# A change to a kernel

A Trainium2 kernel in Tile. Each change is traced through the code before it is run; then its result is given, and at the end why.

## The inputs

From the reference program:

~~~python
D_MODEL = 1024
BATCH = 1
SEQ = 256
DEPTH = 1
N_META = 16
EPS = 1e-6
D_HY = 512
HY_GROUPS = 8
HY_SHORT = 3
HY_EMB = 33
HY_BANDS = (HY_EMB - 1) // 2
HY_FFN = 64
HY_TARGET = 1e-2
HY_DECAY_HI = 0.3
HY_DECAY_LO = 1.5
D_RG = 1024
RG_HEADS = 8
RG_HEAD_DIM = D_RG // RG_HEADS
RG_CONV = 4
RG_C = 8.0
PEER_HEADS = 8
N_KEYS = 128
N_EXPERTS = N_KEYS * N_KEYS
D_KEY = 256
D_HALF = D_KEY // 2
PEER_TOPK = 16
PEER_CHUNK = 16
D_IN = 3 * D_HY + 2 * D_RG + 2 * D_MODEL
DEPTH_2 = 2
N_A = DEPTH_2 // 2
N_B = DEPTH_2 - N_A
HEAD_DIM = 64
CHUNK = 128
N_SG = 12
SG_WIDTH = N_SG * HEAD_DIM
DIL_PAIRS = ((128, 1), (512, 4), (2048, 16))
HEADS_PER_DIL = 4
N_DIL_HEADS = HEADS_PER_DIL * len(DIL_PAIRS)
DIL_Q_WIDTH = N_DIL_HEADS * HEAD_DIM
DIL_OUT_WIDTH = HEADS_PER_DIL * HEAD_DIM
N_MEM = 256
MEM_HEADS = 4
MEM_WIDTH = MEM_HEADS * HEAD_DIM
N_EXPERTS_2 = 16
N_EXPERT_GROUPS = 4
EXPERTS_PER_GROUP = N_EXPERTS_2 // N_EXPERT_GROUPS
TOP_K = 2
D_EXPERT = 1024
MOE_BLOCK = 128
def setup_inputs(seed=0):
    out = dict(first_inputs(seed))
    for name, value in second_inputs(seed + 1).items():
        if name != "x":
            out[name + "_2"] = value
    return out
def setup_inputs(seed=0):
    import zlib
    import numpy as np
    out = dict(_drawn_inputs(seed))
    spreads = {}
    factors = {'rg_gate_b': 4.338, 'sg_ln_g_2': 8.0, 'sg_ln_b_2': 8.0, 'hy_freq': 2.734}
    for name, (base, spread) in spreads.items():
        noise = np.random.default_rng([zlib.crc32(name.encode()), seed]).standard_normal(out[name].shape)
        drawn = base * np.exp(spread * noise) if base else spread * noise
        out[name] = __import__('jax').numpy.asarray(drawn.astype(out[name].dtype))
    for name, factor in factors.items():
        out[name] = (out[name] * factor).astype(out[name].dtype)
    return out
~~~

## The kernel

This version passes the check below. Parts that the changes do not touch are left out, as marked.

~~~python
import math
from contextlib import ExitStack
import numpy as np
import concourse.bass as bass
import concourse.tile as tile
from concourse import mybir
F32 = mybir.dt.float32
F32R = mybir.dt.float32r
I32 = mybir.dt.int32
U32 = mybir.dt.uint32
AF = mybir.ActivationFunctionType
ALU = mybir.AluOpType
AX = mybir.AxisListType
PSUM = bass.MemoryType.PSUM
P = 128
D = 1024
T = 256
L = 272
# ... lines 19 to 21 left out
LN_EPS = 1e-5
# ... lines 23 to 25 left out
RING_B = 4
XGB = 6
CST = 1360
ALPHA = 4.0 ** 0.25
SG = 768
NE = 16
CAP = 64
# ... lines 33 to 42 left out
def _tables():
# ... lines 44 to 58 left out
    tt = np.linspace(0.0, 1.0, L, dtype=np.float32)[:, None]
# ... lines 60 to 68 left out
    rel = (P + q[:, None] - np.arange(2 * P)[None, :])
    msk = [np.where((rel >= 0) & (rel % dil == 0) & (rel <= win), 0.0, -1e30) for win, dil in ((128, 1), (512, 4), (2048, 16))]
# ... lines 71 to 74 left out
def prep(inp):
# ... lines 76 to 80 left out
    parts = [("g_mix", i["g_mix"]), ("b_gate", i["b_gate"]), ("hcw", i["hy_conv_w"]), ("hcb", i["hy_conv_b"]),
             ("skip", i["hy_skip"]), ("rcw", i["rg_conv_w"]), ("rcb", i["rg_conv_b"]), ("rgb", i["rg_gate_b"]),
             ("lam", i["rg_lambda"])]
    off, cols = 0, []
# ... lines 85 to 109 left out
    a["w_in_a"] = _chunks(i["w_in_a_2"][0])
    a["w_out_a"] = _chunks(i["w_out_a_2"][0])
    a["sgwT"] = c2(i["sg_w_2"][0].transpose(2, 0, 1).reshape(P, 12 * P))
    a["sg_bT"] = c2(i["sg_b_2"][0].T)
    a["sg_ln_g"] = i["sg_ln_g_2"][0]
    a["sg_ln_b"] = i["sg_ln_b_2"][0]
    a["w_in_b"] = _chunks(i["w_in_b_2"][0])
    a["w_out_b"] = _chunks(i["w_out_b_2"][0], 512)
    a["w_k"] = _chunks(i["w_k_shared_2"])
# ... lines 119 to 121 left out
    a["w_router"] = c2(i["w_router_2"].reshape(8, P, 16).transpose(1, 0, 2))
    a["b_router"] = i["b_router_2"]
# ... lines 124 to 126 left out
    a["c_id"] = np.eye(P, dtype=np.float32)
    return a
class K:
    def __init__(self, tc, a, ctx):
        self.tc, self.nc, self.a = tc, tc.nc, a
        nc = self.nc
        self.cst = ctx.enter_context(tc.tile_pool(name="cst", bufs=1))
        self.rings = [(ctx.enter_context(tc.tile_pool(name="ringa", bufs=RING_A)), RING_A)]
        self.turn = 0
        self.ident = self.cst.tile([P, P], F32, name="ident")
# ... lines 137 to 144 stand in the diff
        self.rings.append((ctx.enter_context(self.tc.tile_pool(name="ringb", bufs=RING_B)), RING_B))
        self.parts(ctx, 3)
        c = ctx.enter_context(self.tc.tile_pool(name="pack", bufs=1)).tile([P, CST], F32, name="cpack")
        self.nc.scalar.dma_start(c, self.a["c_pack"])
        self.le = c[:, 0:128]
        self.lt = c[:, 128:256]
        self.rel = c[:, 256:512]
        self.msk = c[:, 512:1280].rearrange("p (g n) -> p g n", g=3)
        self.w16 = c[:, 1280:1296]
        self.iota = c[:, 1296:1360]
    def parts(self, ctx, bufs):
        self.hl = ctx.enter_context(self.tc.tile_pool(name="hl", bufs=bufs))
    def slot(self):
        n = self.turn % sum(b for _, b in self.rings)
        self.turn += 1
        for pool, b in self.rings:
            if n < b:
                return pool.tile([P, 2048], F32, name="w")
            n -= b
    def load(self, ap, w=2048, parts=1):
        t = self.slot()
        v = t[:, :w] if parts == 1 else t.rearrange("p (k f) -> p k f", k=parts)
        self.nc.sync.dma_start(v, ap)
        return t
    def load_rows(self, *rows):
        t = self.slot()
        out = []
        for n, r in enumerate(rows):
            v = t[:, n * D:n * D + r.shape[0]]
            self.nc.sync.dma_start(v, bass.AP(tensor=r.tensor, offset=r.offset, ap=[[0, P], [1, r.shape[0]]]))
            out.append(v)
        return out
    def split(self, w):
        hi = self.hl.tile([P, 2048], F32R, name="hi")
        self.nc.scalar.activation(hi, w, AF.Copy)
        return hi, self.rest(w, hi, self.hl.tile([P, 2048], F32R, name="lo"))
    def rest(self, w, hi, lo):
        self.nc.vector.tensor_tensor(out=lo, in0=w, in1=hi.bitcast(F32), op=ALU.subtract)
        return lo
    def load_split(self, ap, k=8):
        hi, lo = self.split(self.load(ap))
# ... lines 186 to 191 stand in the diff
        mm(ps, lhs[0], rhs[1], start=False, stop=False)
        mm(ps, lhs[1], rhs[0], start=False, stop=stop)
def mixing(k, pool_h):
    tc, nc, a, ident = k.tc, k.nc, k.a, k.ident
    es = ExitStack()
    k.ps = es.enter_context(tc.tile_pool(name="ps", bufs=8, space=PSUM))
    pa = es.enter_context(tc.tile_pool(name="pa", bufs=1))
    nv = a["vecs"].shape[1]
    vecs = pa.tile([P, nv], F32, name="vecs")
# ... lines 201 to 204 left out
    k.parts(es, 2)
# ... lines 206 to 209 left out
    ph = eh.enter_context(tc.tile_pool(name="phy", bufs=1))
# ... lines 211 to 214 left out
    with tc.tile_pool(name="pf", bufs=1) as pf:
# ... lines 216 to 236 left out
        rstd = pf.tile([P, L], F32, name="rstd")
# ... lines 238 to 256 left out
        h1 = pf.tile([64, L], F32, name="h1")
        h2 = pf.tile([65, L], F32, name="h2")
        nc.vector.memset(h2[64:65, :], 1.0)
        p1 = k.bank()
# ... lines 261 to 285 left out
    ph = eh.enter_context(tc.tile_pool(name="phx", bufs=1))
# ... lines 287 to 294 left out
        ps = k.bank()
# ... lines 296 to 300 left out
        ps = proj(ct)
        nc.scalar.activation(out, ps, AF.Identity, bias=vec("hcb", ct), scale=vec("hcw", 12 + ct))
# ... lines 303 to 307 left out
        ps = proj(12 + ct)
# ... lines 309 to 337 left out
    prc = tc.tile_pool(name="pr", bufs=1)
    pr = prc.__enter__()
# ... lines 340 to 384 left out
    for i, (t0, n) in enumerate(TT3):
        pt = k.bank()
# ... lines 387 to 391 left out
    for j, (f0, fn) in enumerate(FT3):
# ... lines 393 to 398 left out
        t1 = ph.tile([P, 512], F32, name="t1")
        t2 = ph.tile([P, 512], F32, name="t2")
# ... lines 401 to 407 left out
        ps = k.bank()
# ... lines 409 to 423 left out
        ps = proj(20 + ct, NM)
# ... lines 425 to 434 left out
        ps = proj(28 + ct, NM)
# ... lines 436 to 457 left out
    h1 = [pool_h.tile([P, D], F32, name=f"h1_{i}") for i in range(2)]
# ... lines 459 to 473 left out
    nc.scalar.activation(out, x, AF.Square, accum_out=ss)
    nc.scalar.activation(ss, ss, AF.Sqrt, bias=k.eps6, scale=1.0 / D)
    nc.vector.reciprocal(ss, ss)
    nc.vector.scalar_tensor_tensor(out=out, in0=x, scalar=ss, in1=g_row, op0=ALU.mult, op1=ALU.mult)
def bcast_row(k, pool, ap, n, name, bufs=None):
    t = pool.tile([P, n], F32, name=name, **({"bufs": bufs} if bufs else {}))
    k.nc.scalar.dma_start(t, bass.AP(tensor=ap.tensor, offset=ap.offset, ap=[[0, P], [1, n]]))
    return t
def transpose_rows(k, src, hi, lo, tiles=(0, 1)):
    nc = k.nc
    for i in tiles:
        for q in range(2):
            ps = k.bank()
            for j in range(4):
                nc.tensor.transpose(ps[:, j * P:(j + 1) * P], src[i][:, (q * 4 + j) * P:(q * 4 + j + 1) * P], k.ident)
            p3 = ps.rearrange("p (j t) -> p j t", j=4)
            o = (slice(None), slice(q * 4, q * 4 + 4), slice(i * P, (i + 1) * P))
            nc.scalar.activation(hi[o], p3, AF.Copy)
            if lo is not None:
                k.rest(p3, hi[o], lo[o])
def peer(k, h1, X0, fill=None):
    tc, nc, a = k.tc, k.nc, k.a
    HK = 8
    es = ExitStack()
    pp = es.enter_context(tc.tile_pool(name="pp", bufs=1))
    k.parts(es, 2)
    sm = es.enter_context(tc.tile_pool(name="sm", bufs=2))
    gu = es.enter_context(tc.tile_pool(name="gu", bufs=8))
    accp = es.enter_context(tc.tile_pool(name="acc", bufs=1, space=PSUM))
    k.ps = es.enter_context(tc.tile_pool(name="ps", bufs=4, space=PSUM))
# ... lines 504 to 507 left out
    xT = [pp.tile([P, 8, T], F32R, name=f"xT{s}") for s in range(2)]
    transpose_rows(k, xn, *xT)
    kT = pp.tile([P, 16, P], F32, name="kT")
    nc.scalar.dma_start(kT.rearrange("p c n -> p (c n)"), a["keysT"])
    io16 = pp.tile([P, 16, 16], F32, name="io16")
    nc.gpsimd.iota(io16, pattern=[[0, 16], [1, 16]], base=0, channel_multiplier=0,
                   allow_small_or_imprecise_dtypes=True)
# ... lines 515 to 554 left out
        nc.scalar.activation(g, cs, AF.Exp, bias=nm, accum_out=l)
# ... lines 556 to 558 left out
    def query(h):
        w = k.load_split(a["wq"][h])
        qT = sm.tile([P, 2, T], F32, name="qT")
# ... lines 562 to 566 left out
        for i in range(2):
# ... lines 568 to 571 left out
            sc = sm.tile([P, 256], F32, name="sc")
# ... lines 573 to 575 left out
    def gather(tab, h, i, kk, name):
        r = gu.tile([P, D], F32, name=name)
        nc.gpsimd.indirect_dma_start(out=r, out_offset=None, in_=tab,
                                     in_offset=bass.IndirectOffsetOnAxis(ap=idx[h, i][:, kk:kk + 1], axis=0))
        return r
    def ups(h, i):
        S = sm.tile([P, 16], F32, name="S")
        for kk in range(16):
            r = gather(a["peer_u"], h, i, kk, "ru")
            nc.vector.scalar_tensor_tensor(out=r, in0=r, scalar=1.0, in1=xn[i], op0=ALU.mult, op1=ALU.mult,
                                           accum_out=S[:, kk:kk + 1])
# ... lines 587 to 590 left out
    acc = [accp.tile([P, D], F32, name=f"acc{i}") for i in range(2)]
    def downs(h, i):
        A = act.pop((h, i))
        for kk in range(16):
            r = gather(a["peer_v"], h, i, kk, "rv")
            dg = sm.tile([P, P], F32, name="dg", bufs=4)
            nc.scalar.activation(dg, k.ident, AF.Copy, scale=A[:, kk:kk + 1])
# ... lines 598 to 601 left out
    g_fin = bcast_row(k, pp, a["g_final"], D, "g_fin")
    def finish(i):
        z = gu.tile([P, D], F32, name="ru")
        nc.vector.tensor_add(z, h1[i], acc[i])
        rms_rows(k, sm, z, g_fin, X0[i])
    prev = None
    for n, (h, i) in enumerate(seq):
        if i == 0:
            query(h)
        elif h == 0 and fill is not None:
            fill()
        ups(h, i)
        if prev is not None:
            downs(*prev)
            if prev[0] == HK - 1:
                finish(prev[1])
        prev = (h, i)
# ... lines 619 to 635 stand in the diff
    wk = k.load_split(a["wmk"][layer])
    for c in range(2):
        ps = k.bank()
        for j in range(8):
            k.mm3(ps[:, :256], [x[:, j, c * P:(c + 1) * P] for x in wk], [x[:, j, :] for x in memT], j == 0, j == 7)
        nc.vector.tensor_copy(mkT[:, c, :], ps[:, :256])
    wv = k.load_split(a["wmv"][layer])
    for c in range(2):
        ps = k.bank()
# ... lines 645 to 759 stand in the diff
    transpose_rows(k, X, *xT)
    def projT(name, c, dst, j0):
        w = k.load_split(a[name][c])
        for q in range(2):
            ps = k.bank()
            for j in range(8):
                k.mm3(ps[:, :T], [x[:, j, q * P:(q + 1) * P] for x in w], [x[:, j, :] for x in xT], j == 0, j == 7)
            nc.scalar.activation(dst[:, j0 + q, :], ps[:, :T], AF.Copy)
    qT = p1.tile([P, 6, T], F32, name="qT")
# ... lines 769 to 846 stand in the diff
        return o
    def tt(x, y, op):
# ... lines 849 to 898 stand in the diff
    gt = rt.tile([P, 2, NE], F32, name="gt")
    key = rt.tile([P, 2, NE], F32, name="key")
    most = rt.tile([P, 1], I32, name="most")
# ... lines 902 to 922 stand in the diff
    xgp = es.enter_context(tc.tile_pool(name="xg", bufs=XGB))
    sm = es.enter_context(tc.tile_pool(name="msm", bufs=2))
    psm = es.enter_context(tc.tile_pool(name="psm", bufs=1, space=PSUM))
    es.enter_context(tc.manual_schedule(engines=ENGINES))
    def bank(n):
        return psm.tile([P, 512], F32, name=n)
    XG, GP, ACT, AT, GT = {}, {}, {}, {}, {}
    def dispatch(q, j, name="pt"):
        es = range(q * 4, q * 4 + 4)
        if j == 0:
            for e in es:
                XG[e] = xgp.tile([P, 8, 2, CAP], F32R, name="xg")
        ps = bank(name)
# ... lines 936 to 951 stand in the diff
        for kind, ee, c in (("g", e, 0), ("u", e, 0), ("d", e - 1, 0), ("g", e, 1), ("d", e - 1, 1), ("u", e, 1)):
            if 0 <= ee < NE:
                seq += [(kind, ee, c, r) for r in range(2)]
    names = {"g": "w_gate", "u": "w_up", "d": "w_down"}
    parts, psum, todo = {}, {}, {}
    def prepare(n):
        if n >= len(seq):
            return
        kind, e, c, r = seq[n]
        w = k.load(a[names[kind]][layer, e, r * 512:(r + 1) * 512, c * 512:(c + 1) * 512].rearrange(
            "(k p) f -> p k f", p=P), parts=4)
        parts[n] = k.split(w)
    def later(n, f, *args):
        todo.setdefault(n, []).append((f, args))
    def multiply(n):
# ... lines 967 to 969 left out
        ps = psum[kind, e, c]
        hi, lo = parts.pop(n)
        for j in range(4):
            jj = r * 4 + j
            lhs = (AT[e][:, jj] if kind == "d" else XG[e][:, jj]).rearrange("p s c -> p (s c)")
            for s, part in enumerate((hi, lo)):
                nc.tensor.matmul(ps, lhs, part[:, j * 512:(j + 1) * 512],
                                 start=r == 0 and j == 0 and s == 0, stop=r == 1 and j == 3 and s == 1)
    def halves(ps):
        t = sm.tile([64, 512], F32, name="ht")
        nc.scalar.activation(t, ps[64:128, :], AF.Copy)
# ... lines 981 to 983 left out
    G = {}
    def gate_sum(e, c):
        G[e, c] = halves(psum.pop(("g", e, c)))
    def gate_act(e, c):
        nc.scalar.activation(G[e, c], G[e, c], AF.Silu)
    def up(e, c):
        if c == 0:
            ACT[e] = sm.tile([64, D], F32, name="act", bufs=1)
        u = halves(psum.pop(("u", e, c)))
        nc.gpsimd.tensor_mul(ACT[e][:, c * 512:(c + 1) * 512], G.pop((e, c)), u)
    def turn(e):
        act = ACT.pop(e)
        pt = bank("pt")
        for j in range(8):
            nc.tensor.transpose(pt[:, j * 64:(j + 1) * 64], act[:, j * P:(j + 1) * P], k.ident[:64, :64])
        AT[e] = sm.tile([P, 8, 2, CAP], F32R, name="aT", bufs=1)
        p3 = pt.rearrange("p (j c) -> p j c", j=8)
        nc.scalar.activation(AT[e][:, :, 0, :], p3, AF.Copy)
        nc.vector.tensor_tensor(out=AT[e][:, :, 1, :], in0=p3, in1=AT[e][:, :, 0, :].bitcast(F32), op=ALU.subtract)
# ... lines 1003 to 1013 left out
    def combine(e, c):
        o = O.pop((e, c))
        for i in range(2):
            nc.tensor.matmul(y[i][:, c * 512:(c + 1) * 512], GT[e][:, i * P:(i + 1) * P], o,
                             start=e == 0, stop=e == NE - 1)
    for j in range(8):
        dispatch(0, j, ("pt", "pg", "pu", "pd")[j % 4])
    for n in range(AHEAD):
        prepare(n)
    for n, (kind, e, c, r) in enumerate(seq):
        prepare(n + AHEAD)
        multiply(n)
        if r:
            if kind == "g":
# ... lines 1028 to 1031 left out
                if c == 0 and e:
                    later(n, turn, e - 1)
                if c:
                    later(n + 1, turn_gates, e)
            elif kind == "u":
                later(n, up, e, c)
                if e == NE - 1 and c:
                    later(n, turn, e)
# ... lines 1040 to 1042 left out
        if e % 4 == 2 and e // 4 + 1 < NE // 4 and kind != "d":
            later(n, dispatch, e // 4 + 1, "gu".index(kind) * 2 + c * 4 + r)
        for f, args in todo.pop(n, []):
            f(*args)
    for n in sorted(todo):
        for f, args in todo[n]:
            f(*args)
    g, b = k.load_rows(a["ln2_g"][layer], a["ln2_b"][layer])
    es.close()
    z = es0.enter_context(tc.tile_pool(name="mz", bufs=1)).tile([P, 2, D], F32, name="z")
    for i in range(2):
        nc.vector.scalar_tensor_tensor(out=z[:, i], in0=X[i], scalar=ALPHA, in1=y[i], op0=ALU.mult, op1=ALU.add)
# ... lines 1055 to 1061 stand in the diff
    n = nc.values_load(most[0:1, 0:1], min_val=0, max_val=T)
    with tc.If(n > OVC), ExitStack() as es:
        p1 = es.enter_context(tc.tile_pool(name="ov", bufs=1))
        k.ps = es.enter_context(tc.tile_pool(name="ovps", bufs=2, space=PSUM))
        xT = p1.tile([P, 8, T], F32, name="xT")
        transpose_rows(k, X, xT, None)
        gov = p1.tile([P, 2, NE], F32, name="gov")
        far = p1.tile([P, 2, NE], F32, name="far")
        nc.vector.scalar_tensor_tensor(out=gov, in0=key, scalar=float(OVC), in1=gt, op0=ALU.is_ge, op1=ALU.mult)
        nc.vector.tensor_scalar(far, key, 999.0, None, op0=ALU.is_lt)
        nc.vector.tensor_mul(gov, gov, far)
        act = [p1.tile([P, D], F32, name=f"act{i}") for i in range(2)]
        aT = p1.tile([P, 8, T], F32, name="aT")
        sg = p1.tile([P, 512], F32, name="sg")
        w = [p1.tile([P, 8, 512], F32, name=f"w{i}") for i in range(2)]
        with tc.For_i(0, NE, 1) as e:
            def half(name, c, dst):
                src = a[name][layer, bass.ds(e, 1), :, c * 512:(c + 1) * 512]
                nc.sync.dma_start(dst, src.rearrange("e (k p) f -> p (e k) f", p=P))
# ... lines 1081 to 1085 left out
            for c in range(2):
                half("w_gate", c, w[0])
                half("w_up", c, w[1])
                for i in range(2):
                    nc.scalar.activation(sg, product(xT, w[0], i), AF.Silu)
                    nc.vector.scalar_tensor_tensor(out=act[i][:, c * 512:(c + 1) * 512], in0=sg,
                                                   scalar=gov[:, i, bass.ds(e, 1)], in1=product(xT, w[1], i),
# ... lines 1093 to 1099 left out
def emit(tc, a, out):
    with ExitStack() as ctx:
        k = K(tc, a, ctx)
        nc = k.nc
        px = ctx.enter_context(tc.tile_pool(name="px", bufs=1))
        X = mixing(k, px)
        pk = ctx.enter_context(tc.tile_pool(name="mkv", bufs=1))
        def memory(layer):
            mkT = pk.tile([P, 2, 256], F32, name="mkT")
            mv = pk.tile([P, 2, 256], F32, name="mv")
            mem_kv(k, layer, mkT, mv)
            kv.append((mkT, mv))
# ... lines 1112 to 1121 stand in the diff
    import concourse.bacc as _bacc
    from concourse.bass_utils import run_bass_kernel_spmd as _run
    arrays = prep(inputs)
    nc = _bacc.Bacc("TRN2", target_bir_lowering=False, num_devices=1)
    a = {}
    for n, v in arrays.items():
        arrays[n] = v = np.ascontiguousarray(v)
        a[n] = nc.dram_tensor(n, v.shape, mybir.dt.from_np(v.dtype), kind="ExternalInput").ap()
    out = nc.dram_tensor("out", (T, D), F32, kind="ExternalOutput").ap()
# ... lines 1131 to 1133 left out
    return r.results[0]["out"].reshape(1, T, D)
~~~

## The check

Each version is built for the chip and then run in the instruction-level simulator with its race detector on. The run must end, and the outputs must be finite and agree with the reference within bounds. A version can fail by a data race, a semaphore race, a deadlock, NaN or inf, wrong values, a read of memory that it has not written, or a refusal by the build. The simulator fills memory that was never written with NaN and refuses most reads of bytes that still belong to an earlier tile. Tile gives a tile its slot at its first write; tiles of one tag take their slots in the order in which the code first writes them, while other ready work may be reordered; a deadlock over slots is found when the kernel is built.

## Change 1, to the kernel above

~~~diff
--- before.py
+++ after.py
@@ -137,8 +137,8 @@
         nc.scalar.dma_start(self.ident, a["c_id"])
         self.eps6 = self.cst.tile([P, 1], F32, name="eps6")
         nc.vector.memset(self.eps6, EPS)
-        self.eps5 = self.cst.tile([P, 1], F32, name="eps5")
-        nc.vector.memset(self.eps5, LN_EPS)
+        self.mhalf = self.cst.tile([P, 1], F32, name="mhalf")
+        nc.vector.memset(self.mhalf, -0.5)
         self.ones = self.cst.tile([P, P], F32, name="ones")
         nc.vector.memset(self.ones, 1.0)
     def grow(self, ctx):
@@ -186,6 +186,13 @@
         return [x.rearrange("p (k c) -> p k c", k=k) for x in (hi, lo)]
     def bank(self):
         return self.ps.tile([P, 512], F32, name="bank")
+    def wide(self):
+        return self.ps.tile([P, 1024], F32, name="wide", bufs=2)
+    def rsqrt(self, pool, v, eps):
+        r = pool.tile([P, 1], F32, name="rstd")
+        self.nc.gpsimd.tensor_scalar(r, v, eps, None, op0=ALU.add)
+        self.nc.gpsimd.tensor_tensor(out=r, in0=r, in1=self.mhalf, op=ALU.pow)
+        return r
     def mm3(self, ps, lhs, rhs, start, stop):
         mm = self.nc.tensor.matmul
         mm(ps, lhs[0], rhs[0], start=start, stop=False)
@@ -619,17 +626,17 @@
     downs(*prev)
     finish(1)
     es.close()
-def layer_norm_rows(k, pool, x, g_row, b_row, out, n=D):
+def layer_norm_rows(k, pool, x, st, g_row, b_row, out, n=D, step=512):
     nc = k.nc
-    mu = pool.tile([P, 1], F32, name="mu")
-    va = pool.tile([P, 1], F32, name="va")
-    nc.vector.tensor_reduce(out=mu, in_=x, axis=AX.X, op=ALU.add)
-    nc.vector.tensor_scalar(mu, mu, -1.0 / n, None, op0=ALU.mult)
-    nc.scalar.activation(out, x, AF.Square, bias=mu, accum_out=va)
-    nc.scalar.activation(va, va, AF.Sqrt, bias=k.eps5, scale=1.0 / n)
-    nc.vector.reciprocal(va, va)
-    nc.vector.scalar_tensor_tensor(out=out, in0=x, scalar=mu, in1=g_row, op0=ALU.add, op1=ALU.mult)
-    nc.vector.scalar_tensor_tensor(out=out, in0=out, scalar=va, in1=b_row, op0=ALU.mult, op1=ALU.add)
+    mv = pool.tile([P, 2], F32, name="mv")
+    nc.vector.bn_aggr(mv, st)
+    r = k.rsqrt(pool, mv[:, 1:2], LN_EPS)
+    for c in range(0, n, step):
+        o = x[:, c:c + step]
+        nc.vector.scalar_tensor_tensor(out=o, in0=o, scalar=mv[:, 0:1], in1=g_row[:, c:c + step],
+                                       op0=ALU.subtract, op1=ALU.mult)
+        nc.vector.scalar_tensor_tensor(out=out[:, c:c + step], in0=o, scalar=r, in1=b_row[:, c:c + step],
+                                       op0=ALU.mult, op1=ALU.add)
 def mem_kv(k, layer, mkT, mv):
     nc, a = k.nc, k.a
     memT = k.load_split(a["memT"])
@@ -645,115 +652,151 @@
         for j in range(8):
             k.mm3(ps[:, :256], [x[:, j, c * P:(c + 1) * P] for x in memT], [x[:, j, :] for x in wv], j == 0, j == 7)
         nc.scalar.activation(mv[:, c, :], ps[:, :256], AF.Copy)
-def softmax_rows(k, pool, s, out, scale=1.0):
-    nc = k.nc
-    m = pool.tile([P, 1], F32, name="smx_m")
-    l = pool.tile([P, 1], F32, name="smx_l")
-    nc.vector.tensor_reduce(out=m, in_=s, axis=AX.X, op=ALU.max)
-    nc.vector.tensor_scalar(m, m, -scale, None, op0=ALU.mult)
-    nc.scalar.activation(out, s, AF.Exp, bias=m, scale=scale, accum_out=l)
-    nc.vector.reciprocal(l, l)
-    nc.vector.tensor_scalar(out, out, l, None, op0=ALU.mult)
-def mem_attention(k, pool, qmT, mkT, mv, moT):
-    nc = k.nc
-    for h in range(4):
-        c, o = h // 2, (h % 2) * 64
-        pT = pool.tile([P, 2, T], F32, name="mpT")
-        for i in range(2):
-            ps = k.bank()
-            nc.tensor.matmul(ps[:, :256], qmT[o:o + 64, c, i * P:(i + 1) * P], mkT[o:o + 64, c, :],
+class MemAttention:
+    def __init__(self, k, pool, qmT, mkT, mv, moT):
+        self.k, self.pool, self.qmT, self.mkT, self.mv, self.moT = k, pool, qmT, mkT, mv, moT
+        self.pr = {}
+    def weights(self, i):
+        k, nc, pool = self.k, self.k.nc, self.pool
+        ps = k.wide().rearrange("p (h n) -> p h n", h=4)
+        for h in range(4):
+            c, o = h % 2, h // 2 * 64
+            nc.tensor.matmul(ps[:, h, :], self.qmT[o:o + 64, c, i * P:(i + 1) * P], self.mkT[o:o + 64, c, :],
                              start=True, stop=True)
-            pr = pool.tile([P, 256], F32, name="mpr")
-            softmax_rows(k, pool, ps[:, :256], pr, 0.125)
-            pt = k.bank()
+        m = pool.tile([P, 4], F32, name="mam", bufs=1)
+        l = pool.tile([P, 4], F32, name="mal", bufs=1)
+        nc.vector.tensor_reduce(out=m, in_=ps, axis=AX.X, op=ALU.max)
+        nc.vector.tensor_scalar(m, m, -0.125, None, op0=ALU.mult)
+        pr = pool.tile([P, 4, 256], F32, name="mpr", bufs=2)
+        for h in range(4):
+            nc.scalar.activation(pr[:, h, :], ps[:, h, :], AF.Exp, bias=m[:, h:h + 1], scale=0.125,
+                                 accum_out=l[:, h:h + 1])
+        nc.vector.reciprocal(l, l)
+        nc.gpsimd.tensor_tensor(out=pr, in0=pr, in1=l[:, :, None].to_broadcast([P, 4, 256]), op=ALU.mult)
+        self.pr[i] = pr
+    def mix(self, i):
+        k, nc, pool = self.k, self.k.nc, self.pool
+        pr = self.pr.pop(i)
+        pt = k.wide().rearrange("p (h m t) -> p h m t", h=4, m=2)
+        for h in range(4):
             for m in range(2):
-                nc.tensor.transpose(pt[:, m * P:(m + 1) * P], pr[:, m * P:(m + 1) * P], k.ident)
-            nc.scalar.activation(pT[:, :, i * P:(i + 1) * P], pt[:, :256].rearrange("p (m t) -> p m t", m=2), AF.Copy)
+                nc.tensor.transpose(pt[:, h, m, :], pr[:, h, m * P:(m + 1) * P], k.ident)
+        pT = pool.tile([P, 4, 2, P], F32, name="mpT", bufs=1)
+        nc.scalar.activation(pT[:, 0:2], pt[:, 0:2], AF.Copy)
+        nc.vector.tensor_copy(pT[:, 2:4], pt[:, 2:4])
         po = k.bank()
-        for m in range(2):
-            nc.tensor.matmul(po[o:o + 64, :256], mv[:, m, h * 64:(h + 1) * 64], pT[:, m, :], start=m == 0, stop=m == 1)
-        nc.scalar.activation(moT[0][o:o + 64, c, :], po[o:o + 64, :256], AF.Copy)
-        k.rest(po[o:o + 64, :256], moT[0][o:o + 64, c, :], moT[1][o:o + 64, c, :])
-def out_proj_ln(k, pool, name, cat, nk, x, layer, out):
+        for h in range(4):
+            c, o = h % 2, h // 2 * 64
+            for m in range(2):
+                nc.tensor.matmul(po[o:o + 64, c * P:(c + 1) * P], self.mv[:, m, c * P + o:c * P + o + 64], pT[:, h, m, :],
+                                 start=m == 0, stop=m == 1)
+        po = po[:, :2 * P].rearrange("p (c t) -> p c t", c=2)
+        o = (slice(None), slice(None), slice(i * P, (i + 1) * P))
+        nc.scalar.activation(self.moT[0][o], po, AF.Copy)
+        k.rest(po, self.moT[0][o], self.moT[1][o])
+def out_proj_ln(k, pool, name, cat, nk, X, layer):
     nc, a = k.nc, k.a
     n = 2048 // nk
-    z = k.slot()
+    st = [pool.tile([P, D // 256, 6], F32, name=f"st{i}") for i in range(2)]
     for c in range(D // n):
         w = k.load_split(a[name][c], nk)
         for i in range(2):
             ps = k.bank()
-            for j in range(nk):
-                k.mm3(ps[:, :n], [x[:, i * P:(i + 1) * P] for x in cat[j]], [x[:, j, :] for x in w],
-                      j == 0, j == nk - 1)
-            nc.vector.scalar_tensor_tensor(out=z[:, i * D + c * n:i * D + (c + 1) * n], in0=x[i][:, c * n:(c + 1) * n],
-                                           scalar=ALPHA, in1=ps[:, :n], op0=ALU.mult, op1=ALU.add)
+            for m, (j, parts) in enumerate(cat):
+                k.mm3(ps[:, :n], [x[:, i * P:(i + 1) * P] for x in parts], [x[:, j, :] for x in w],
+                      m == 0, m == nk - 1)
+            z = X[i][:, c * n:(c + 1) * n]
+            nc.vector.scalar_tensor_tensor(out=z, in0=z, scalar=ALPHA, in1=ps[:, :n], op0=ALU.mult, op1=ALU.add)
+            for q in range(n // 256):
+                nc.vector.bn_stats(st[i][:, c * n // 256 + q, :], z[:, q * 256:(q + 1) * 256])
     g, b = k.load_rows(a["ln1_g"][layer], a["ln1_b"][layer])
     for i in range(2):
-        layer_norm_rows(k, pool, z[:, i * D:(i + 1) * D], g, b, out[i])
-def layer_a(k, X, out, mkT, mv):
+        layer_norm_rows(k, pool, X[i], st[i], g, b, X[i])
+def layer_a(k, X, mkT, mv):
     tc, nc, a = k.tc, k.nc, k.a
     es = ExitStack()
-    k.ps = es.enter_context(tc.tile_pool(name="ps", bufs=8, space=PSUM))
+    k.ps = es.enter_context(tc.tile_pool(name="ps", bufs=4, space=PSUM))
     p1 = es.enter_context(tc.tile_pool(name="la", bufs=1))
     sm = es.enter_context(tc.tile_pool(name="lasm", bufs=2))
-    sgw = k.load(a["sgwT"], 1536).rearrange("p (g n) -> p g n", n=P)
-    wT = p1.tile([P, 12, P], F32, name="wT")
-    nc.vector.tensor_tensor(out=wT, in0=sgw[:, :12, :], in1=k.le[:, None, :].to_broadcast([P, 12, P]), op=ALU.mult)
-    sgb = p1.tile([P, 12], F32, name="sgb")
-    nc.scalar.dma_start(sgb, a["sg_bT"])
-    lg, lb = k.load_rows(a["sg_ln_g"], a["sg_ln_b"])
     xT = [p1.tile([P, 8, T], F32R, name=f"xT{s}") for s in range(2)]
     transpose_rows(k, X, *xT)
     u = [p1.tile([P, SG], F32, name=f"u{i}") for i in range(2)]
     gv = [p1.tile([P, SG], F32, name=f"gv{i}") for i in range(2)]
-    for c in (3, 4, 5, 0, 1, 2):
-        w = k.load_split(a["w_in_a"][c])
-        dst = u if c < 3 else gv
-        for i in range(2):
-            ps = k.bank()
-            for j in range(8):
-                k.mm3(ps[:, :256], [x[:, j, i * P:(i + 1) * P] for x in xT], [x[:, j, :] for x in w], j == 0, j == 7)
-            nc.scalar.activation(dst[i][:, (c % 3) * 256:(c % 3 + 1) * 256], ps[:, :256], AF.Gelu)
+    st = [p1.tile([P, 3, 6], F32, name=f"gst{i}") for i in range(2)]
     qmT = p1.tile([P, 2, T], F32, name="qmT")
+    moT = [p1.tile([P, 2, T], F32R, name=f"moT{s}") for s in range(2)]
+    mixT = [p1.tile([P, 6, T], F32R, name=f"mixT{s}") for s in range(2)]
+    ma = MemAttention(k, sm, qmT, mkT, mv, moT)
     w = k.load_split(a["w_in_a"][6])
     for c in range(2):
         ps = k.bank()
         for j in range(8):
             k.mm3(ps[:, :T], [x[:, j, c * P:(c + 1) * P] for x in w], [x[:, j, :] for x in xT], j == 0, j == 7)
-        nc.vector.tensor_copy(qmT[:, c, :], ps[:, :T])
-    moT = [p1.tile([P, 2, T], F32R, name=f"moT{s}") for s in range(2)]
-    mem_attention(k, sm, qmT, mkT, mv, moT)
-    mixT = [p1.tile([P, 6, T], F32R, name=f"mixT{s}") for s in range(2)]
-    ln = p1.tile([P, 2, SG], F32, name="lnv")
+        nc.scalar.activation(qmT[:, c, :], ps[:, :T], AF.Copy)
+    def inner(c):
+        w = k.load_split(a["w_in_a"][c])
+        dst, q = (u, c) if c < 3 else (gv, c - 3)
+        for i in range(2):
+            ps = k.bank()
+            for j in range(8):
+                k.mm3(ps[:, :256], [x[:, j, i * P:(i + 1) * P] for x in xT], [x[:, j, :] for x in w], j == 0, j == 7)
+            o = dst[i][:, q * 256:(q + 1) * 256]
+            nc.scalar.activation(o, ps[:, :256], AF.Gelu)
+            if c >= 3:
+                nc.vector.bn_stats(st[i][:, q, :], o)
+    ma.weights(0)
+    inner(3)
+    ma.weights(1)
+    sgw = k.load(a["sgwT"], 1536).rearrange("p (g n) -> p g n", n=P)
+    wT = p1.tile([P, 12, P], F32, name="wT")
+    nc.gpsimd.tensor_tensor(out=wT, in0=sgw[:, :12, :], in1=k.le[:, None, :].to_broadcast([P, 12, P]), op=ALU.mult)
+    sgb = p1.tile([P, 12], F32, name="sgb")
+    nc.scalar.dma_start(sgb, a["sg_bT"])
+    inner(4)
+    ma.mix(0)
+    lg, lb = k.load_rows(a["sg_ln_g"], a["sg_ln_b"])
+    inner(5)
+    ma.mix(1)
     for i in range(2):
-        layer_norm_rows(k, sm, gv[i], lg, lb, ln[:, i], SG)
-    for q in range(3):
+        layer_norm_rows(k, sm, gv[i], st[i], lg, lb, gv[i], SG, 256)
+    def spread(q):
         ps = k.bank()
-        for g in range(4):
-            nc.tensor.matmul(ps[:, g * P:(g + 1) * P], wT[:, q * 4 + g, :],
-                             ln[:, :, (q * 4 + g) * 64:(q * 4 + g + 1) * 64], start=True, stop=True)
-        p4 = ps.rearrange("p (g i d) -> p g i d", g=4, i=2)
+        for i in range(2):
+            for g in range(4):
+                nc.tensor.matmul(ps[:, i * 256 + g * 64:i * 256 + (g + 1) * 64], wT[:, q * 4 + g, :],
+                                 gv[i][:, (q * 4 + g) * 64:(q * 4 + g + 1) * 64], start=True, stop=True)
         for i in range(2):
             s = sm.tile([P, 4, 64], F32, name="s")
-            nc.vector.tensor_tensor(out=s, in0=p4[:, :, i, :],
+            nc.vector.tensor_tensor(out=s, in0=ps[:, i * 256:(i + 1) * 256].rearrange("p (g d) -> p g d", g=4),
                                     in1=sgb[:, q * 4:q * 4 + 4, None].to_broadcast([P, 4, 64]), op=ALU.add)
             uu = u[i][:, q * 256:(q + 1) * 256]
-            nc.vector.tensor_mul(uu, uu, s.rearrange("p g d -> p (g d)"))
-            pt = k.bank()
+            nc.gpsimd.tensor_mul(uu, uu, s.rearrange("p g d -> p (g d)"))
+    def turn(q):
+        pt = k.bank()
+        for i in range(2):
             for j in range(2):
-                nc.tensor.transpose(pt[:, j * P:(j + 1) * P], uu[:, j * P:(j + 1) * P], k.ident)
-            p3 = pt[:, :256].rearrange("p (j t) -> p j t", j=2)
-            o = (slice(None), slice(q * 2, q * 2 + 2), slice(i * P, (i + 1) * P))
-            nc.scalar.activation(mixT[0][o], p3, AF.Copy)
-            k.rest(p3, mixT[0][o], mixT[1][o])
-    cat = [[x[:, j, :] for x in mixT] for j in range(6)] + [[x[:, j, :] for x in moT] for j in range(2)]
-    out_proj_ln(k, p1, "w_out_a", cat, 8, X, 0, out)
+                nc.tensor.transpose(pt[:, (j * 2 + i) * P:(j * 2 + i + 1) * P],
+                                    u[i][:, q * 256 + j * P:q * 256 + (j + 1) * P], k.ident)
+        p3 = pt.rearrange("p (j t) -> p j t", j=2)
+        o = (slice(None), slice(q * 2, q * 2 + 2))
+        nc.scalar.activation(mixT[0][o], p3, AF.Copy)
+        k.rest(p3, mixT[0][o], mixT[1][o])
+    inner(0)
+    spread(0)
+    inner(1)
+    spread(1)
+    turn(0)
+    inner(2)
+    spread(2)
+    turn(1)
+    turn(2)
+    cat = [(6 + j, [x[:, j, :] for x in moT]) for j in range(2)] + [(j, [x[:, j, :] for x in mixT]) for j in range(6)]
+    out_proj_ln(k, p1, "w_out_a", cat, 8, X, 0)
     es.close()
-DIL = ((128, 1), (512, 4), (2048, 16))
-def layer_b(k, X, out, mkT, mv):
+def layer_b(k, X, mkT, mv):
     tc, nc, a = k.tc, k.nc, k.a
     es = ExitStack()
-    k.ps = es.enter_context(tc.tile_pool(name="ps", bufs=8, space=PSUM))
+    k.ps = es.enter_context(tc.tile_pool(name="ps", bufs=4, space=PSUM))
     p1 = es.enter_context(tc.tile_pool(name="lb", bufs=1))
     sm = es.enter_context(tc.tile_pool(name="lbsm", bufs=2))
     xT = [p1.tile([P, 8, T], F32R, name=f"xT{s}") for s in range(2)]
@@ -769,78 +812,112 @@
     kT = p1.tile([P, 6, T], F32, name="kT")
     qmT = p1.tile([P, 2, T], F32, name="qmT")
     v = [p1.tile([P, SG], F32, name=f"v{i}") for i in range(2)]
-    for c in range(3):
-        projT("w_k", c, kT, c * 2)
-        projT("w_in_b", c, qT, c * 2)
-    projT("w_in_b", 3, qmT, 0)
-    for c in range(3):
+    mixT = [p1.tile([P, 2, T], F32R, name=f"mixT{s}") for s in range(2)]
+    moT = [p1.tile([P, 2, T], F32R, name=f"moT{s}") for s in range(2)]
+    ma = MemAttention(k, sm, qmT, mkT, mv, moT)
+    def values(c):
         w = k.load_split(a["w_v"][c])
         for i in range(2):
             ps = k.bank()
             for j in range(8):
                 k.mm3(ps[:, :256], [x[:, j, i * P:(i + 1) * P] for x in xT], [x[:, j, :] for x in w], j == 0, j == 7)
-            nc.vector.tensor_copy(v[i][:, c * 256:(c + 1) * 256], ps[:, :256])
-    mixT = [p1.tile([P, 2, T], F32R, name=f"mixT{s}") for s in range(2)]
-    rel, msk = k.rel, k.msk
-    for hh in range(4):
-        pT = sm.tile([P, 3, 3, P], F32, name="pT")
+            nc.scalar.activation(v[i][:, c * 256:(c + 1) * 256], ps[:, :256], AF.Copy)
+    bias, sc, pT = {}, {}, {}
+    def offsets(hh):
+        t = sm.tile([P, 3, 256], F32, name="bias", bufs=1)
+        for g in range(3):
+            slope = float(np.float32(2.0) ** np.float32(-8.0 * (g * 4 + hh + 1) / 12.0))
+            nc.gpsimd.tensor_scalar(t[:, g, :], k.rel, -slope, None, op0=ALU.mult)
+        nc.gpsimd.tensor_add(t, t, k.msk)
+        bias[hh] = t
+    def weights(hh):
         for i in range(2):
             nk = P * (i + 1)
-            sc = sm.tile([P, 3, nk], F32, name=f"sc{i}")
+            ps = k.wide().rearrange("p (g n) -> p g n", n=256)[:, :3, :nk]
             for g in range(3):
-                head = g * 4 + hh
-                c, o = head // 2, (head % 2) * 64
-                slope = float(np.float32(2.0) ** np.float32(-8.0 * (head + 1) / 12.0))
-                ps = k.bank()
-                nc.tensor.matmul(ps[:, :nk], qT[o:o + 64, c, i * P:(i + 1) * P], kT[o:o + 64, c, :nk],
+                c, o = (g * 4 + hh) // 2, (hh % 2) * 64
+                nc.tensor.matmul(ps[:, g, :], qT[o:o + 64, c, i * P:(i + 1) * P], kT[o:o + 64, c, :nk],
                                  start=True, stop=True)
-                bias = sm.tile([P, nk], F32, name=f"bias{i}")
-                nc.gpsimd.tensor_scalar(bias, rel[:, P - i * P:2 * P], -slope, None, op0=ALU.mult)
-                nc.gpsimd.tensor_add(bias, bias, msk[:, g, P - i * P:2 * P])
-                nc.vector.scalar_tensor_tensor(out=sc[:, g, :], in0=ps[:, :nk], scalar=0.125, in1=bias,
-                                               op0=ALU.mult, op1=ALU.add)
-            s2 = sc.rearrange("p g n -> p (g n)")
-            softmax_rows(k, sm, s2, s2)
+            t = sm.tile([P, 3, nk], F32, name=f"sc{i}")
+            nc.vector.scalar_tensor_tensor(out=t, in0=ps, scalar=0.125, in1=bias[hh][:, :, P - i * P:],
+                                           op0=ALU.mult, op1=ALU.add)
+            m = sm.tile([P, 1], F32, name="m")
+            l = sm.tile([P, 1], F32, name="l")
+            nc.vector.tensor_reduce(out=m, in_=t, axis=AX.XY, op=ALU.max)
+            nc.vector.tensor_scalar(m, m, -1.0, None, op0=ALU.mult)
+            nc.scalar.activation(t, t, AF.Exp, bias=m, accum_out=l)
+            nc.vector.reciprocal(l, l)
+            nc.gpsimd.tensor_scalar(t, t, l, None, op0=ALU.mult)
+            sc[hh, i] = t
+    def turn(hh):
+        pT[hh] = sm.tile([P, 3, 3, P], F32, name="pT")
+        for i in range(2):
+            t = sc.pop((hh, i))
+            pt = k.wide().rearrange("p (g n) -> p g n", n=256)[:, :3, :P * (i + 1)]
             for g in range(3):
-                pt = k.bank()
                 for m in range(i + 1):
-                    nc.tensor.transpose(pt[:, m * P:(m + 1) * P], sc[:, g, m * P:(m + 1) * P], k.ident)
-                nc.scalar.activation(pT[:, g, i:2 * i + 1, :], pt[:, :nk].rearrange("p (m t) -> p m t", t=P), AF.Copy)
+                    nc.tensor.transpose(pt[:, g, m * P:(m + 1) * P], t[:, g, m * P:(m + 1) * P], k.ident)
+            o = pT[hh][:, :, i:2 * i + 1, :].rearrange("p g m t -> p g (m t)")
+            if i:
+                nc.vector.tensor_copy(o, pt)
+            else:
+                nc.scalar.activation(o, pt, AF.Copy)
+    def mix(hh):
         c, o = hh // 2, (hh % 2) * 64
-        po = k.bank()
         for i in range(2):
             n = 0
             for g in range(3):
                 vc = (g * 4 + hh) * 64
                 for m in range(i + 1):
-                    nc.tensor.matmul(po[o:o + 64, i * P:(i + 1) * P], v[m][:, vc:vc + 64], pT[:, g, i + m, :],
-                                     start=n == 0, stop=n == 3 * (i + 1) - 1)
+                    nc.tensor.matmul(po[o:o + 64, c * T + i * P:c * T + (i + 1) * P], v[m][:, vc:vc + 64],
+                                     pT[hh][:, g, i + m, :], start=n == 0, stop=n == 3 * (i + 1) - 1)
                     n += 1
-        nc.scalar.activation(mixT[0][o:o + 64, c, :], po[o:o + 64, :256], AF.Copy)
-        k.rest(po[o:o + 64, :256], mixT[0][o:o + 64, c, :], mixT[1][o:o + 64, c, :])
-    moT = [p1.tile([P, 2, T], F32R, name=f"moT{s}") for s in range(2)]
-    mem_attention(k, sm, qmT, mkT, mv, moT)
-    cat = [[x[:, j, :] for x in y] for y in (mixT, moT) for j in range(2)]
-    out_proj_ln(k, p1, "w_out_b", cat, 4, X, 1, out)
+        if hh % 2:
+            nc.scalar.activation(mixT[0][:, c, :], po[:, c * T:(c + 1) * T], AF.Copy)
+            k.rest(po[:, c * T:(c + 1) * T], mixT[0][:, c, :], mixT[1][:, c, :])
+    offsets(0)
+    projT("w_in_b", 3, qmT, 0)
+    ma.weights(0)
+    projT("w_k", 0, kT, 0)
+    ma.weights(1)
+    projT("w_in_b", 0, qT, 0)
+    ma.mix(0)
+    offsets(1)
+    projT("w_k", 1, kT, 2)
+    ma.mix(1)
+    projT("w_in_b", 1, qT, 2)
+    projT("w_k", 2, kT, 4)
+    projT("w_in_b", 2, qT, 4)
+    weights(0)
+    weights(1)
+    values(0)
+    turn(0)
+    offsets(2)
+    weights(2)
+    values(1)
+    turn(1)
+    offsets(3)
+    weights(3)
+    values(2)
+    po = k.bank()
+    mix(0)
+    turn(2)
+    mix(1)
+    turn(3)
+    mix(2)
+    mix(3)
+    cat = [(2 + j, [x[:, j, :] for x in moT]) for j in range(2)] + [(j, [x[:, j, :] for x in mixT]) for j in range(2)]
+    out_proj_ln(k, p1, "w_out_b", cat, 4, X, 1)
     es.close()
-def route(k, pool, X, xT):
-    nc, a = k.nc, k.a
-    wr = pool.tile([P, 8, NE], F32, name="wr")
-    nc.scalar.dma_start(wr, a["w_router"])
-    br = bcast_row(k, pool, a["b_router"], NE, "br")
+def route(k, pool, X, gt, key, most, wr, br):
+    nc = k.nc
     n = [0]
+    V = nc.vector
     def t(*shape):
         n[0] += 1
         return pool.tile([P, *shape], F32, name=f"rt{n[0]}")
     def bc(v, m):
         return v[:, :, None].to_broadcast([P, v.shape[1], m])
-    ps = k.bank()
-    for i in range(2):
-        for j in range(8):
-            nc.tensor.matmul(ps[:, i * NE:(i + 1) * NE], xT[:, j, i * P:(i + 1) * P], wr[:, j, :],
-                             start=j == 0, stop=j == 7)
-    lg = ps[:, :2 * NE].rearrange("p (i e) -> p i e", i=2)
-    V = nc.vector
     def red(x, op):
         o = t(x.shape[1])
         V.tensor_reduce(out=o, in_=x, axis=AX.X, op=op)
@@ -849,50 +926,60 @@
         o = t(*x.shape[1:])
         V.tensor_tensor(out=o, in0=x, in1=y, op=op)
         return o
-    pr = tt(lg, bc(red(lg, ALU.max), NE), ALU.subtract)
-    nc.scalar.activation(pr, pr, AF.Exp)
-    s = red(pr, ALU.add)
+    xT = pool.tile([P, 8, T], F32, name="xT")
+    ps = k.bank()
+    for i in range(2):
+        for q in range(2):
+            pt = k.bank()
+            for j in range(4):
+                nc.tensor.transpose(pt[:, j * P:(j + 1) * P], X[i][:, (q * 4 + j) * P:(q * 4 + j + 1) * P], k.ident)
+            o = xT[:, q * 4:q * 4 + 4, i * P:(i + 1) * P]
+            nc.scalar.activation(o, pt.rearrange("p (j t) -> p j t", j=4), AF.Copy)
+        for r in range(2):
+            for j in range(8):
+                nc.tensor.matmul(ps[r * 64:(r + 1) * 64, i * NE:(i + 1) * NE],
+                                 xT[:, j, i * P + r * 64:i * P + (r + 1) * 64], wr[:, j, :], start=j == 0, stop=j == 7)
+    lg = ps[:, :2 * NE].rearrange("p (i e) -> p i e", i=2)
+    m = red(lg, ALU.max)
+    V.tensor_scalar(m, m, -1.0, None, op0=ALU.mult)
+    pr, s = t(2, NE), t(2)
+    for i in range(2):
+        nc.scalar.activation(pr[:, i, :], lg[:, i, :], AF.Exp, bias=m[:, i:i + 1], accum_out=s[:, i:i + 1])
     V.reciprocal(s, s)
     V.tensor_tensor(out=pr, in0=pr, in1=bc(s, NE), op=ALU.mult)
     sel = tt(pr, br[:, None, :].to_broadcast([P, 2, NE]), ALU.add)
     s4 = sel.rearrange("p i (g c) -> p (i g) c", c=4)
-    q = [s4[:, :, c] for c in range(4)]
-    h1, l1 = tt(q[0], q[1], ALU.max), tt(q[0], q[1], ALU.min)
-    h2, l2 = tt(q[2], q[3], ALU.max), tt(q[2], q[3], ALU.min)
-    t1 = tt(h1, h2, ALU.max)
-    t2 = tt(tt(h1, h2, ALU.min), tt(l1, l2, ALU.max), ALU.max)
-    gs = tt(t1, t2, ALU.add).rearrange("p (i g) -> p i g", i=2)
+    pairs = t(8, 6)
+    for o, d in ((0, 1), (3, 2), (5, 3)):
+        V.tensor_tensor(out=pairs[:, :, o:o + 4 - d], in0=s4[:, :, :4 - d], in1=s4[:, :, d:], op=ALU.add)
+    gs = red(pairs, ALU.max).rearrange("p (i g) -> p i g", i=2)
     def first_max(x, m):
         v = tt(x, bc(red(x, ALU.max), m), ALU.is_equal)
         v = tt(v, k.w16[:, None, NE - m:].to_broadcast([P, 2, m]), ALU.mult)
         return tt(v, bc(red(v, ALU.max), m), ALU.is_equal)
-    G = first_max(gs, 4)
-    G16 = G.rearrange("p i g -> p (i g)")[:, :, None].to_broadcast([P, 8, 4])
-    off = t(2, 4)
-    V.tensor_scalar(off, G, 1.0, 1e30, op0=ALU.subtract, op1=ALU.mult)
-    sm = tt(s4, G16, ALU.mult)
-    sm = tt(sm, off.rearrange("p i g -> p (i g)")[:, :, None].to_broadcast([P, 8, 4]), ALU.add)
+    off = first_max(gs, 4)
+    V.tensor_scalar(off, off, 1.0, 1e30, op0=ALU.subtract, op1=ALU.mult)
+    sm = tt(s4, off.rearrange("p i g -> p (i g)")[:, :, None].to_broadcast([P, 8, 4]), ALU.add)
     sm = sm.rearrange("p (i g) c -> p i (g c)", i=2)
     o1 = first_max(sm, NE)
     s2 = t(2, NE)
     V.scalar_tensor_tensor(out=s2, in0=o1, scalar=-3e30, in1=sm, op0=ALU.mult, op1=ALU.add)
     M = tt(o1, first_max(s2, NE), ALU.add)
-    gt = tt(pr, M, ALU.mult)
-    s = red(gt, ALU.add)
-    V.reciprocal(s, s)
-    V.tensor_tensor(out=gt, in0=gt, in1=bc(s, NE), op=ALU.mult)
     pk = k.bank()
     nc.tensor.matmul(pk[:, 0:NE], k.lt, M[:, 0, :], start=True, stop=True)
     nc.tensor.matmul(pk[:, NE:2 * NE], k.ones, M[:, 0, :], start=True, stop=False)
     nc.tensor.matmul(pk[:, NE:2 * NE], k.lt, M[:, 1, :], start=False, stop=True)
-    key = t(2, NE)
     V.tensor_scalar(key, M, -1000.0, 1000.0, op0=ALU.mult, op1=ALU.add)
     V.tensor_tensor(out=key, in0=key, in1=pk[:, :2 * NE].rearrange("p (i e) -> p i e", i=2), op=ALU.add)
     pn = k.bank()
     for i in range(2):
         nc.tensor.matmul(pn[:, :NE], k.ones, M[:, i, :], start=i == 0, stop=i == 1)
-    return gt, key, pn[:, :NE]
-def moe(k, layer, X, out, fill=None):
+    pm = tt(pr, M, ALU.mult)
+    s = red(pm, ALU.add)
+    V.reciprocal(s, s)
+    V.tensor_tensor(out=gt, in0=pm, in1=bc(s, NE), op=ALU.mult)
+    V.tensor_reduce(out=most, in_=pn[:, :NE], axis=AX.X, op=ALU.max)
+def moe(k, layer, X, fill=None):
     tc, nc, a = k.tc, k.nc, k.a
     es0, es = ExitStack(), ExitStack()
     rt = es0.enter_context(tc.tile_pool(name="mrt", bufs=1))
@@ -902,21 +989,22 @@
     psy = es0.enter_context(tc.tile_pool(name="psy", bufs=1, space=PSUM))
     y = [psy.tile([P, D], F32, name=f"y{i}") for i in range(2)]
     pm = es.enter_context(tc.tile_pool(name="mo", bufs=1))
+    wr = rt.tile([P, 8, NE], F32, name="wr")
+    nc.scalar.dma_start(wr, a["w_router"])
+    br = bcast_row(k, rt, a["b_router"], NE, "br")
+    hp = [[pm.tile([P, D], F32R, name=f"h{i}{s}") for s in range(2)] for i in range(2)]
     with tc.tile_pool(name="rt", bufs=1) as rp, tc.tile_pool(name="rps", bufs=4, space=PSUM) as k.ps:
-        xT = rp.tile([P, 8, T], F32, name="xT")
-        transpose_rows(k, X, xT, None)
-        g_, k_, n_ = route(k, rp, X, xT)
-        nc.vector.tensor_reduce(out=most, in_=n_, axis=AX.X, op=ALU.max)
-        nc.vector.tensor_copy(gt, g_)
-        nc.vector.tensor_copy(key, k_)
-    Pm = [pm.tile([P, NE, CAP], F32R, name=f"Pm{i}") for i in range(2)]
-    hp = []
+        route(k, rp, X, gt, key, most, wr, br)
+        for i in range(2):
+            nc.scalar.activation(hp[i][0], X[i], AF.Copy)
+            nc.gpsimd.tensor_tensor(out=hp[i][1], in0=X[i], in1=hp[i][0].bitcast(F32), op=ALU.subtract)
+    Pm = [[pm.tile([P, 4, CAP], F32R, name=f"Pm{i}{q}") for q in range(4)] for i in range(2)]
     for i in range(2):
-        nc.vector.tensor_tensor(out=Pm[i], in0=k.iota[:, None, :].to_broadcast([P, NE, CAP]),
-                                in1=key[:, i, :, None].to_broadcast([P, NE, CAP]), op=ALU.is_equal)
-        hp.append([pm.tile([P, D], F32R, name=f"h{i}{s}") for s in range(2)])
-        nc.scalar.activation(hp[i][0], X[i], AF.Copy)
-        k.rest(X[i], *hp[i])
+        nc.vector.tensor_tensor(out=Pm[i][0], in0=k.iota[:, None, :].to_broadcast([P, 4, CAP]),
+                                in1=key[:, i, :4, None].to_broadcast([P, 4, CAP]), op=ALU.is_equal)
+    for e in range(4, NE):
+        for i in range(2):
+            nc.gpsimd.tensor_scalar(Pm[i][e // 4][:, e % 4, :], k.iota, key[:, i, e:e + 1], None, op0=ALU.is_equal)
     if fill is not None:
         with tc.tile_pool(name="fps", bufs=2, space=PSUM) as k.ps:
             fill()
@@ -936,16 +1024,19 @@
         for s in range(2):
             for i in range(2):
                 nc.tensor.matmul(ps[:, s * 256:(s + 1) * 256], hp[i][s][:, j * P:(j + 1) * P],
-                                 Pm[i][:, q * 4:q * 4 + 4, :].rearrange("p e c -> p (e c)"),
+                                 Pm[i][q].rearrange("p e c -> p (e c)"),
                                  start=i == 0, stop=i == 1)
         src = ps.rearrange("p (s e c) -> p e s c", s=2, e=4)
         for e in es:
-            nc.scalar.activation(XG[e][:, j], src[:, e % 4], AF.Copy)
+            if q or e % 2 == 0:
+                nc.scalar.activation(XG[e][:, j], src[:, e % 4], AF.Copy)
+            else:
+                nc.vector.tensor_copy(XG[e][:, j], src[:, e % 4])
     def gates(e):
         GP[e] = sm.tile([P, 2, 2, CAP], F32, name="GP")
         for i in range(2):
             for s in range(2):
-                nc.gpsimd.tensor_scalar(GP[e][:, i, s, :], Pm[i][:, e, :].bitcast(F32), gt[:, i, e:e + 1], None,
+                nc.gpsimd.tensor_scalar(GP[e][:, i, s, :], Pm[i][e // 4][:, e % 4, :].bitcast(F32), gt[:, i, e:e + 1], None,
                                         op0=ALU.mult)
     seq = []
     for e in range(NE + 1):
@@ -1055,7 +1146,10 @@
     overflow(k, layer, X, gt, key, most, z)
     with tc.tile_pool(name="ln2", bufs=2) as sm:
         for i in range(2):
-            layer_norm_rows(k, sm, z[:, i], g, b, out[i])
+            st = sm.tile([P, 4, 6], F32, name="st")
+            for c in range(4):
+                nc.vector.bn_stats(st[:, c, :], z[:, i, c * 256:(c + 1) * 256])
+            layer_norm_rows(k, sm, z[:, i], st, g, b, X[i])
     es0.close()
 def overflow(k, layer, X, gt, key, most, z):
     tc, nc, a = k.tc, k.nc, k.a
@@ -1112,10 +1206,10 @@
         kv = []
         peer(k, X, X, lambda: memory(0))
         k.grow(ctx)
-        layer_a(k, X, X, *kv[0])
-        moe(k, 0, X, X, lambda: memory(1))
-        layer_b(k, X, X, *kv[1])
-        moe(k, 1, X, X)
+        layer_a(k, X, *kv[0])
+        moe(k, 0, X, lambda: memory(1))
+        layer_b(k, X, *kv[1])
+        moe(k, 1, X)
         for i in range(2):
             nc.sync.dma_start(out[i * P:(i + 1) * P, :], X[i])
 def kernel(**inputs):
~~~

### Trace

**Step 1. Hunks in order.**
- K.__init__: `eps5` becomes `mhalf`, a [P,1] tile of -0.5.
- K: adds `wide()` ([P,1024] PSUM, bufs=2) and `rsqrt` (gpsimd add, then pow).
- `layer_norm_rows`: takes bn statistics `st`; works in place on `x`, by column steps.
- `softmax_rows` and `mem_attention` become `MemAttention`, whose tags are mam, mal, mpr and mpT.
- `out_proj_ln`: writes z into X and collects `st`; `cat` carries indices.
- `layer_a`: ps bufs 8 to 4; new order; `spread` and `turn`; `ln` removed.
- `layer_b`: ps bufs 4; `offsets`, `weights`, `turn`, `mix`; bias bufs=1; one `po`.
- `route`: own transposes, 64-row logit matmuls, pair sums; fills gt, key and most.
- `moe`: `hp` low parts on gpsimd, `Pm` split into four tiles per i; dispatch copies split over ACT and DVE; final layer norm by bn.
- `emit`: new call signatures.

**Step 2. PSUM space.** A `wide` tile is 1024 × 4 = 4096 B, two banks. Two of them take 4 banks and `bank` takes 4 more, 8 in all, in both layers. In moe, `y` takes 2 × 2 banks and rps takes 4. Only layer_a and layer_b call `wide`, and there `k.ps` is their own pool. The space fits exactly.

**Step 3. `rsqrt`.** `mhalf` is memset in the constructor before any use. Variance plus 1e-5, raised to -0.5, is the wanted factor. Is an in-place gpsimd pow legal? All operands are SBUF [P,1] fp32; the Trainium skill does not say whether the GPSIMD pow operation is accepted. The passing code already uses gpsimd `tensor_scalar` and `tensor_mul`, so only the opcode is uncertain. A small doubt stays open.

**Step 4. Layer norm.** For each column block, `o = (x-mean)*g` is written into x, then `out = o*r + b`. `st` was complete before `bn_aggr`, so overwriting x does not disturb the mean. In layer_a n=768 and step=256: blocks 0, 256, 512, matching three `st` rows. Elsewhere n=1024 and step=512, with four rows of 256 columns. Equal counts make the aggregate exact. In `out_proj_ln`, nk=8 gives n=256 and row c+0; nk=4 gives n=512 and rows 2c+q. All rows 0..3 are written.

**Step 5. MemAttention indices.** For h=0..3, (c,o) is (0,0),(1,0),(0,64),(1,64). The value columns `c * P + o` and output `po[o:o+64, c*P...]` use the same pair, so the head permutation is consistent. Could two row tiles write one bank? Row tile 0 writes h=0,1, columns 0..511, bank 0; row tile 64 writes h=2,3, bank 1. The rule that different row tiles of one tiling mode may not write one bank and quadrant at one time is respected.

In `mix`, ACT reads `pt[:, 0:2]` (bank 0) and DVE `pt[:, 2:4]` (bank 1). The `po` groups have K=128, and each finishes m=0,1 before the next start in its quadrant. The Trainium skill's PSUM page says `first_mm` clears bits and not data, so h=1's start leaves h=0's sums alone. mpr has bufs=2 for i=0,1, both live until their `mix`; mam and mal die within `weights`. No slot cycle.

**Step 6. layer_a order.** `spread(q)` reads all of wT and normalised gv; both layer norms precede `spread(0)`. `inner(0)` writes u columns 0..255 before `spread(0)` multiplies them. `turn(q)` puts transposes at (j*2+i)*128, and "p (j t)" with t=256 gives j then i*128+t, the mixT layout. The matmul output i*256+g*64 matches the view used for s. The lg/lb slot is held across `inner(5)`, which needs one further ring slot.

**Step 7. Bias slot, bufs=1.** `offsets(0)` and `offsets(1)` both come before `weights(0)`, the reader of `bias[0]`. Does this lock? The first write of tile 1 must wait until `weights(0)`'s two `scalar_tensor_tensor` have read tile 0. Those need qT, kT, a wide tile, sc0/sc1 and bias[0]. The gpsimd work they rest on, `offsets(0)`, precedes `offsets(1)`; the steps of projT and `weights` that those two reads need use no gpsimd. The gpsimd multiplies of `ma.weights(0)` and `(1)` also come earlier. So even a gpsimd stalled at `offsets(1)` blocks nothing on the path to the release. `offsets(2)` follows `weights(1)`, and `offsets(3)` follows `weights(2)`. No cycle.

**Step 8. Other layer_b slots.** sc0 and sc1 have two slots: filled for hh=0,1, freed by `turn(0)` before `weights(2)` and by `turn(1)` before `weights(3)`. pT has two: `mix(0)` before `turn(2)`, `mix(1)` before `turn(3)`. In `weights`, o=(hh%2)*64 is the same for all three g, so one tile has one row group. bias[:, :, 128:] has 128 columns for i=0 and 256 for i=1, equal to nk.

**Step 9. `po` shared over four heads.** hh=0 and 2 share quadrants 0,1 and the bank. Can hh=2's start cut into hh=0's group? pT[2] reuses pT[0]'s slot, released after `mix(0)`. Within one head, i=0 comes from an ACT copy and i=1 from a DVE copy; could i=1 start first? Tile tracks same-bank pairs within a tensor, and gives two TensorE instructions queue order, so the groups stay in written order. Column c is read at odd hh, once both halves exist; ACT and DVE reads beside later PE writes are serialised by the same tracker.

**Step 10. `route`.** Bank first writes run pt, pt, ps, pt, pt, then pk and pn, with four slots; the first pt is free after its copy. Logit groups use rows 0..63 or 64..127 and columns i*16; each completes all eight j. `pairs` covers columns 0..2, 3..4 and 5: all six pairs, whose maximum is the top-two sum. `off` is 0 or -1e30, so dropping the multiplication changes no choice. `m` is negated before the Exp bias. key, gt and most are written under the passed names.

**Step 11. `moe`.** `Pm[i][0]` comes from DVE, e=4..15 from gpsimd into tile e//4, column e%4; both readers use those indices. `hp` operands are SBUF, legal for gpsimd. In `dispatch` at q=0, ACT and DVE both read one bank; Tile's bank tracker serialises the engines. X is overwritten only in the final norm, after overflow and `z` read it.

**Step 12. SBUF.** In layer_b, mpr grows from 2 KiB to 8 KiB and bias keeps 3 KiB; layer_a loses `ln` and gains about as much. The total cannot be formed because RING_A is left out. A modest doubt.

**Step 13. Weighing.** No fault was followed to a failure. The riskiest new access is `offsets(1)` rewriting the single bias slot before `weights(0)`; it is closed because `in1=bias[hh][:, :, P - i * P:]` needs no later gpsimd work. Remaining doubts are a build refusal over gpsimd pow or space. The version is expected to pass.

Verdict before the run: it passes the check (chance of passing: 79 in 100).

### Result

The version passed the check.

## Why change 1 passed

A near version was refused by the build:

~~~text
AssertionError: tensor_tensor on nc.gpsimd: is_equal with in0 dt.float32, in1 dt.float32 and out dt.float32r has no Pool-engine datapath: with a floating-point out the Pool engine runs only pow, or add, subtract and mult on floating-point inputs (neuron-cc: NCC_IBIR766 "the Pool engine only supports pow/add/subtract/mult for float TensorTensor", or NCC_IXCG966 / NCC_IXCG083 when in0 is a 32- or 64-bit integer); use nc.vector.tensor_tensor
  line 1225, in kernel: emit(tc, a, out)
  line 1209, in emit: moe(k, 0, X, lambda: memory(1))
  line 1004, in moe: (nc.gpsimd if q else nc.vector).tensor_tensor(
~~~

From that version to this one (the hunks that bear on the fault; 3 others are left out):

~~~diff
--- before.py
+++ after.py
@@ -1000,9 +1000,10 @@
             nc.gpsimd.tensor_tensor(out=hp[i][1], in0=X[i], in1=hp[i][0].bitcast(F32), op=ALU.subtract)
     Pm = [[pm.tile([P, 4, CAP], F32R, name=f"Pm{i}{q}") for q in range(4)] for i in range(2)]
-    for q in range(4):
-        for i in range(2):
-            (nc.gpsimd if q else nc.vector).tensor_tensor(
-                out=Pm[i][q], in0=k.iota[:, None, :].to_broadcast([P, 4, CAP]),
-                in1=key[:, i, q * 4:q * 4 + 4, None].to_broadcast([P, 4, CAP]), op=ALU.is_equal)
+    for i in range(2):
+        nc.vector.tensor_tensor(out=Pm[i][0], in0=k.iota[:, None, :].to_broadcast([P, 4, CAP]),
+                                in1=key[:, i, :4, None].to_broadcast([P, 4, CAP]), op=ALU.is_equal)
+    for e in range(4, NE):
+        for i in range(2):
+            nc.gpsimd.tensor_scalar(Pm[i][e // 4][:, e % 4, :], k.iota, key[:, i, e:e + 1], None, op0=ALU.is_equal)
     if fill is not None:
         with tc.tile_pool(name="fps", bufs=2, space=PSUM) as k.ps:
~~~

The easiest place to break was the one-hot build that feeds `dispatch`. This version does the Pool part with `nc.gpsimd.tensor_scalar(Pm[i][e // 4][:, e % 4, :], k.iota, key[:, i, e:e + 1], None, op0=ALU.is_equal)`. The key is a [P,1] scalar, so this is not a two-tensor instruction. Group 0 stays on `nc.vector.tensor_tensor`.

The near version called `(nc.gpsimd if q else nc.vector).tensor_tensor(... op=ALU.is_equal)`, so for q = 1, 2 and 3 a Pool tensor_tensor compare was to write an F32R tile. The message names exactly that form. Its rule, which comes from the message and not from a skill page, is that with a floating-point out a Pool tensor_tensor runs only pow, add, subtract and mult on floating-point inputs.

The two forms fill the same entries: e = 4 to 15 is 12 experts, times 2 row tiles is 24 instructions, against 3 × 2 = 6 before. Each writes column block e % 4 of tile e // 4, which `dispatch` and `gates` read.

The other printed Pool tensor_tensor calls stay inside the rule: `ALU.pow` in `rsqrt`, `ALU.mult` for `wT` and `pr`, and `ALU.subtract` for `hp`. The pass shows that the builder accepts the compare as tensor_scalar. A run on a chip: not run.

The trace in hindsight. The forecast was right, but the step on `Pm`, step 11, checked only the indices of `Pm` (its "SBUF, legal for gpsimd" is about `hp`) and did not ask whether Pool may run `is_equal`, the risk that the near version met. Step 13 picked the bias slot as riskiest; the ordering argument of step 7 holds.

Step 6 is false: "`spread(q)` reads all of wT". Each call reads 4 of the 12 blocks, `wT[:, q * 4 + g, :]`, and 4 × 64 = 256 columns of `gv[i]`.

Step 8 is false: "bias[:, :, 128:] has 128 columns for i=0 and 256 for i=1". For i=1 the slice starts at 0.

Step 3's open door on pow is settled by the message, which lists pow. Step 12 rested on the left-out RING_A; the pass settles that the space fits.

To carry over. When elementwise work moves to Pool, check each instruction form together with its operation and output dtype: the message limits a float-output Pool tensor_tensor to pow, add, subtract and mult, while here the same compare was accepted as a tensor_scalar with a [P,1] key.
